# A change to a kernel

A Trainium2 kernel in Tile for eight cores. Each change is traced through the code before it is run; then its result is given, and at the end why.

## The inputs

From the reference program:

~~~python
D_MODEL = 1024
BATCH = 1
SEQ = 1024
DEPTH = 1
ATTN_HEADS = 8
HEAD_DIM = 64
KV_GROUPS = 2
HEADS_PER_GROUP = ATTN_HEADS // KV_GROUPS
ATTN_DIM = ATTN_HEADS * HEAD_DIM
KV_DIM = KV_GROUPS * HEAD_DIM
N_NSA_BRANCHES = 3
CMP_BLOCK = 32
CMP_STRIDE = 16
CMP_HIDDEN = 2 * HEAD_DIM
SLC_BLOCK = 64
N_SELECT = 16
WINDOW = 512
Q_BLOCK = 64
FORCE_BONUS = 1000.0
RWKV_HEADS = 8
RWKV_HEAD_DIM = 64
RWKV_DIM = RWKV_HEADS * RWKV_HEAD_DIM
W_LORA = 64
A_LORA = 64
G_LORA = 128
RWKV_MIX_DIM = 3 * RWKV_DIM + W_LORA + A_LORA + G_LORA
N_BRANCHES = 2
D_FF = 4 * D_MODEL
NSA_DIM = ATTN_DIM + 6 * KV_DIM + N_NSA_BRANCHES * ATTN_HEADS
PROJ_DIM = NSA_DIM + RWKV_MIX_DIM + N_BRANCHES * D_MODEL
RMS_EPS = 1e-6
GN_EPS = 64e-5
NEG_INF = -1e30
kernel_name = "nsa_rwkv7_gated_hybrid"
~~~

The reference program's inputs, by name, type and shape, before any split over the cores:

~~~text
x: bfloat16 [1, 1024, 1024]
mix_norm: bfloat16 [1, 1024]
w_in: bfloat16 [1, 1024, 5144]
q_gain: bfloat16 [1, 64]
k_gain: bfloat16 [1, 3, 64]
cmp_pos: bfloat16 [1, 2, 32, 64]
cmp_w1: bfloat16 [1, 2, 2048, 128]
cmp_w2: bfloat16 [1, 2, 128, 64]
w_attn_branch: bfloat16 [1, 512, 1024]
tok_mix: bfloat16 [1, 1792]
w0: bfloat16 [1, 512]
w_lora_up: bfloat16 [1, 64, 512]
a0: bfloat16 [1, 512]
a_lora_up: bfloat16 [1, 64, 512]
g_lora_up: bfloat16 [1, 128, 512]
k_k: bfloat16 [1, 512]
k_a: bfloat16 [1, 512]
r_k: bfloat16 [1, 8, 64]
ln_x_w: bfloat16 [1, 512]
ln_x_b: bfloat16 [1, 512]
w_rwkv_branch: bfloat16 [1, 512, 1024]
w_out: bfloat16 [1, 1024, 1024]
ffn_norm: bfloat16 [1, 1024]
w_ffn_up: bfloat16 [1, 1024, 4096]
w_ffn_down: bfloat16 [1, 4096, 1024]
~~~

## The kernel

This version passes the check below. Parts that the changes do not touch are left out, as marked.

~~~python
import contextlib
import math
import ml_dtypes
import numpy as np
import concourse.bass as bass
from concourse import mybir
ALL = ("core_a", "core_b", "hbm")
F32 = mybir.dt.float32
BF16 = mybir.dt.bfloat16
F16 = mybir.dt.float16
ACT = mybir.ActivationFunctionType
ALU = mybir.AluOpType
AX = mybir.AxisListType
GROUP = [list(range(8))]
NEG = -1.0e30
DECAY = math.exp(-0.5)
SMALL_M = -1.0e7
def input_shard_spec():
    return {
        "x": (None, ALL, None),
        "w_lora_up": (None, None, ALL),
        "a_lora_up": (None, None, ALL),
# ... lines 23 to 31 left out
def _constants():
# ... lines 33 to 68 left out
    off, o = {}, 0
    for k in names:
        off[k] = (o, c[k].shape[1])
        o += c[k].shape[1]
    return np.concatenate([c[k] for k in names], 1).astype(ml_dtypes.bfloat16), off
def kernel(tc, ins, outs):
    nc = tc.nc
    out = outs[0]
    PE, V, A, G, SY = nc.tensor, nc.vector, nc.scalar, nc.gpsimd, nc.sync
    def mm(o, l, r, start=True, stop=True):
        return PE.matmul(o, lhsT=l, rhs=r, start=start, stop=stop, skip_group_check=True)
    pid = nc.partition_id()
    cdata, coff = _constants()
    ctab = nc.inline_tensor(cdata, name="ctab")
    st = contextlib.ExitStack()
    with st:
        cp = st.enter_context(tc.tile_pool(name="cp", bufs=1))
        bg = st.enter_context(tc.tile_pool(name="bg", bufs=4))
        ps2 = st.enter_context(tc.tile_pool(name="ps2", bufs=4, space=bass.MemoryType.PSUM))
        ps1 = st.enter_context(tc.tile_pool(name="ps1", bufs=3, space=bass.MemoryType.PSUM))
        pso = st.enter_context(tc.tile_pool(name="pso", bufs=1, space=bass.MemoryType.PSUM))
        wks = contextlib.ExitStack()
        wk = wks.enter_context(tc.tile_pool(name="wk", bufs=1))
        def PO(shape, dt=F32):
            return pso.tile(shape, dt, tag="po", name="po")
        NOSYNC = mybir.DependencyInfo(mybir.DependencyClass.NoSync, mybir.DependencyReason.DATA)
        tabs = [[], []]
        def tab(n, inst):
            if n:
                for e in tabs[0]:
                    tc.add_manual_dep(inst.ins, e.ins.name, NOSYNC, reason="table order")
            else:
                tabs[0].append(inst)
            return inst
        def P1(shape, dt=F32):
            return ps1.tile(shape, dt, tag="p1", name="p1")
        def P2(shape, dt=F32):
            return ps2.tile(shape, dt, tag="p2", name="p2")
        def T(name, shape, dt, pool=None):
            return (pool or cp).tile(shape, dt, name=name)
        A.preload_act_table_set("abs_reciprocal_sqrt_and_small")
        w_in = ins["w_in"][0]
        ph1 = contextlib.ExitStack()
        phL = contextlib.ExitStack()
        pL = phL.enter_context(tc.tile_pool(name="phL", bufs=1, side="right"))
        p1p = ph1.enter_context(tc.tile_pool(name="ph1", bufs=1))
        xo = T("xo", [128, 1024], BF16)
        SY.dma_start(out=xo[:], in_=ins["x"][0])
        mnb = T("mnb", [128, 8], BF16)
        A.dma_start(out=mnb[:], in_=ins["mix_norm"][0].rearrange("(k p) -> p k", p=128))
        cst = T("cst", [128, cdata.shape[1]], BF16)
        A.dma_start(out=cst[:, 0:256], in_=ctab[:, 0:256])
        lw = T("lw", [128, 64], BF16)
        A.dma_start(out=lw[0:64, :], in_=ins["w_lora_up"][0])
        A.dma_start(out=lw[64:128, :], in_=ins["a_lora_up"][0])
        lg = T("lg", [128, 64], BF16)
        A.dma_start(out=lg[:], in_=ins["g_lora_up"][0])
        def C(k):
            o, n = coff[k]
            return cst[:, o:o + n]
        mkt = T("mkt", [1, 8], F32)
        marks = []
        SYNC = mybir.DependencyInfo(mybir.DependencyClass.Sync, mybir.DependencyReason.DATA)
        def mark():
            trig = [i for i in nc.cur_bb.bb.instructions if "HostgenTrigger" in type(i).__name__ or "HostgenTrigger" in str(i)][-1]
            with tc.issue_after(trig):
                m = G.memset(mkt[:, len(marks):len(marks) + 1], 0.0)
            marks.append(m)
        def hold(dma):
            tc.add_manual_dep(dma.ins, marks[-1].ins.name, SYNC, reason="after the exchange")
        wv = w_in.rearrange("(kt p) c -> p kt c", p=128)
        wL = p1p.tile([128, 8, 256], BF16, name="wL", tag="wL")
        SY.dma_start(out=wL[:], in_=wv[:, :, 2840:3096])
        wR = p1p.tile([128, 8, 256], BF16, name="wR", tag="wR")
        for j in (1, 0, 2):
            SY.dma_start(out=wR[:, :, 64 * j:64 * j + 64], in_=wv[:, :, bass.ds(pid * 64 + 1304 + 512 * j, 64)])
        SY.dma_start(out=wR[:, :, 192:256], in_=wv[:, :, bass.ds(pid * 64, 64)])
        def col(ap):
            return ap.rearrange("(p o) -> p o", o=1)
        lo64 = slice(0, 64)
        NV = 40
        vb = T("vb", [128, NV], BF16)
        vf = T("vf", [128, NV], F32)
        w2 = T("w2", [128, 2, 64], BF16)
        pos = T("pos", [32, 2, 64], BF16)
        rows = T("rows", [128, 3, 64], BF16)
        mnf = T("mnf", [128, 8], F32)
        epst = T("epst", [128, 4], F32)
        V.memset(epst[:, 0:1], 1e-6)
        V.memset(epst[:, 1:2], -0.5)
        V.memset(epst[:, 2:3], 8.0 * math.log(2.0))
        V.tensor_copy(out=mnf[:], in_=mnb[:])
        q3 = [T("q%d" % b, [128, 1024], F16) for b in range(3)]
        ksT = T("ksT", [128, 1024], F16)
        kwT = T("kwT", [128, 1024], F16)
        kcT = T("kcT", [128, 64], F16)
        mu = ins["tok_mix"][0]
        SY.dma_start(out=vb[lo64, 22:24], in_=ins["k_gain"][0, 1:3].rearrange("a c -> c a"))
        SY.dma_start(out=vb[64:128, 21:22], in_=col(ins["q_gain"][0]))
        SY.dma_start(out=vb[lo64, 16:19], in_=mu[0:1536].rearrange("(j c) -> c j", c=512)[bass.ds(pid * 64, 64), :])
        def vec(j, r=slice(0, 128)):
            return vf[r, j:j + 1]
        def rsqrt(o, i):
            G.tensor_tensor(out=o, in0=i, in1=epst[0:i.shape[0], 1:2].to_broadcast(list(i.shape)), op=ALU.pow)
        zt = T("zt", [128, 128], BF16)
        id2 = T("id2", [128, 128], BF16)
        identh = T("identh", [128, 128], F16)
        V.tensor_copy(out=identh[:], in_=C("ident"))
        onesh = T("onesh", [128, 128], F16)
        ssq = T("ssq", [128, 2], F32)
        scr = p1p.tile([128, 1024], BF16, name="scr", tag="scr")
        A.activation(scr[:], xo[:], ACT.Square, accum_out=ssq[:, 0:1])
        ssq_ = tab(0, A.activation(ssq[:, 1:2], ssq[:, 0:1], ACT.Abs_reciprocal_sqrt, scale=1.0 / 1024, bias=epst[:, 0:1]))
        with tc.issue_after(ssq_.ins):
            ld = A.dma_start
            ld(out=vb[:, 19:21], in_=mu[1536:1792].rearrange("(k p) -> p k", p=128))
            for j, k in enumerate(["w0", "a0", "k_k", "k_a"]):
                ld(out=vb[lo64, 24 + j:25 + j], in_=col(ins[k][0]))
            ld(out=vb[lo64, 28:29], in_=col(ins["r_k"][0].flatten()))
        dg = T("dg", [128, 128], F16, p1p)
        V.tensor_scalar(out=dg[:], in0=C("ident"), scalar1=ssq[:, 1:2], scalar2=None, op0=ALU.mult)
        uo = [T("uo%d" % h, [128, 4, 128], F16, p1p) for h in range(2)]
        wKV = p1p.tile([128, 8, 768], BF16, name="wKV", tag="wKV")
        sqk_ = T("sqk_", [128, 256], F16, p1p)
        rsk = T("rsk", [128, 256], F32, p1p)
        gk = T("gk", [128, 2, 3, 128], F16, pL)
        lo_ = T("lo_", [128, 2, 128], F16, p1p)
        kvR = T("kvR", [128, 8, 2, 3, 128], F16, pL)
        w1 = T("w1", [128, 2, 16, 128], BF16, pL)
        wG = T("wG", [128, 8, 260], BF16, pL)
        uT = [pL.tile([128, 8, 4, 128], F16, name="uT%d" % h, tag="uT%d" % h) for h in range(2)]
        for h in range(2):
            pt = P1([128, 4, 128])
            for k in range(4):
                mm(pt[:, k, :], xo[:, (4 * h + k) * 128:(4 * h + k + 1) * 128], dg[:])
            uo_ = V.tensor_tensor(out=uo[h][:], in0=pt[:], in1=mnf[:, 4 * h:4 * h + 4].unsqueeze(2).to_broadcast([128, 4, 128]), op=ALU.mult)
            with tc.collective(replica_groups=GROUP, shared_outs=[uT[h][:]], sems=1, stream="u%d" % h) as cc:
                (rv,) = cc.sems
                cc.remote_dma_broadcast_einops(uT[h][:], uo[h][:], remote_sem=rv, repeat="R p k t -> S p R k t")
                cc.wait_inc(rv, 16, acquire=[uT[h][:]])
        with tc.issue_after(uo_.ins):
            gv = nc.vector.partition_id() // 4
            gvt = T("gvt", [1, 1], F32)
            V.tensor_copy(out=gvt[:], in_=epst[0:1, bass.ds(gv, 1)])
            V.tensor_copy(out=onesh[:], in_=C("blockones"))
            V.memset(zt[:], 0.0)
# ... lines 215 to 234 left out
        with tc.issue_after(uo_.ins):
# ... lines 236 to 240 left out
            V.tensor_copy(out=vf[:, 22:24], in_=vb[:, 22:24])
            V.tensor_scalar(out=vf[:, 29:34], in0=vb[:, 16:21], scalar1=-1.0, scalar2=1.0, op0=ALU.mult, op1=ALU.add)
            V.tensor_scalar(out=vf[:, 34:36], in0=vb[:, 24:26], scalar1=0.5, scalar2=None, op0=ALU.mult)
            V.tensor_scalar(out=vf[:, 36:37], in0=vb[:, 27:28], scalar1=0.5, scalar2=None, op0=ALU.mult)
            V.tensor_scalar(out=vf[:, 37:38], in0=vb[:, 27:28], scalar1=-0.5, scalar2=1.0, op0=ALU.mult, op1=ALU.add)
            V.tensor_scalar(out=vf[64:128, 38:39], in0=vb[64:128, 21:22], scalar1=0.125, scalar2=None, op0=ALU.mult)
        hold(SY.dma_start(out=wKV[:], in_=wv[:, :, 512:1280]))
# ... lines 248 to 264 left out
        def proj(c0):
            p = [P2([128, 512]) for _ in range(2)]
            for kh in range(2):
                for h in range(2):
                    for kt in range(4 * kh, 4 * kh + 4):
                        mm(p[h][:], wR[:, kt, c0:c0 + 128],
                           uT[kh][:, 4 * h:4 * h + 4, kt % 4, :], kt == 0, kt == 7)
            return p
# ... lines 273 to 276 left out
        def mixup(j, nm):
            s = psh[nm]
            G.memset(s[0:64, 0:2], 0.0)
            V.tensor_copy(out=s[64:128, 1:2], in_=s[0:64, 513:514])
            m = T("m_" + nm, [128, 512], F16, wk)
            V.tensor_scalar(out=m[:], in0=s[:, 2:514], scalar1=vec(29 + j), scalar2=None, op0=ALU.mult)
            V.scalar_tensor_tensor(out=m[:], in0=s[:, 1:513], scalar=vec(16 + j), in1=m[:], op0=ALU.mult, op1=ALU.add)
            mix[nm] = m
        p0 = proj(0)
        def evac(nm, p, r):
            for h in range(2):
                A.activation(psh[nm][64 * h:64 * h + 64, 2:514], p[h][r, :], ACT.Copy)
        evac("k", p0, slice(64, 128))
        mixup(1, "k")
        sq = T("sqk", [128, 512], BF16, wk)
        A.activation(sq[:], mix["k"][:], ACT.Square, scale=vec(26))
        pk = P1([128, 512])
        mm(pk[:], C("blockones"), sq[:])
        rn = T("rn", [128, 512], F32, wk)
        V.tensor_scalar(out=rn[:], in0=pk[:], scalar1=1e-24, scalar2=None, op0=ALU.max)
        tab(0, A.activation(rn[:], rn[:], ACT.Abs_reciprocal_sqrt))
        lm = []
        def lomix(j):
            m = wk.tile([128, 1024], F16, name="ml%d" % j, tag="ml%d" % j)
            V.tensor_scalar(out=m[:], in0=lor[:, j, 2:1026], scalar1=vec(32 + j), scalar2=None, op0=ALU.mult)
            V.scalar_tensor_tensor(out=m[:], in0=lor[:, j, 1:1025], scalar=vec(19 + j), in1=m[:], op0=ALU.mult, op1=ALU.add)
            lm.append(m)
        lomix(0)
        p = proj(128)
# ... lines 306 to 311 left out
        sq = p1p.tile([128, 1024], F16, name="sqq", tag="scr")
        for h in range(2):
            A.activation(sq[rq, 512 * h:512 * h + 512], p[h][rq, :], ACT.Square, scale=0.125)
        rs_t = p1p.tile([128, 1024], F32, name="rs_t", tag="wL")
        for h in range(2):
            pm = P1([128, 512])
            mm(pm[rq, :], onesh[rq, rq], sq[rq, 512 * h:512 * h + 512])
            tab(0, A.activation(rs_t[rq, 512 * h:512 * h + 512], pm[rq, :], ACT.Abs_reciprocal_sqrt, bias=epst[rq, 0:1]))
        A.activation(sqk_[:], pk4[:, 0:2].rearrange("p g t -> p (g t)"), ACT.Square, scale=0.125)
        pm = P1([128, 256])
        mm(pm[:], onesh[:], sqk_[:])
        tab(0, A.activation(rsk[:], pm[:], ACT.Abs_reciprocal_sqrt, bias=epst[:, 0:1]))
        pvv = P1([128, 2, 2, 64])
        for kt in range(8):
            mm(pvv[:], uo[kt // 4][:, kt % 4, :], w5[:, kt, 1:3, 1, :, :], kt == 0, kt == 7)
        tab(1, A.activation(lm[0][0:64, :], lm[0][0:64, :], ACT.Tanh))
        za, aa = T("zw", [128, 512], F32, wk), T("za", [128, 512], F16, wk)
        for j, dst in enumerate((za, aa)):
            pz = P1([128, 512])
            r = slice(64 * j, 64 * j + 64)
            for h in range(2):
                mm(pz[64 * h:64 * h + 64, :], lw[r, :], lm[0][r, 512 * h:512 * h + 512])
            tab(1, A.activation(dst[:], pz[:], ACT.Tanh, scale=0.5, bias=vec(34 + j)))
        for a_ in range(2):
            ra = slice(64 * a_, 64 * a_ + 64)
# ... lines 337 to 352 left out
        kvP = [wk.tile([128, 1024], F16, name="kvP%d" % c, tag="ml0" if c else "kvP") for c in range(2)]
# ... lines 354 to 356 left out
        def sel_first():
            return V.tensor_copy(out=t8(ksT[0:64, :]), in_=own(slice(0, 64), 0))
        def sel_rest():
            l = [V.tensor_copy(out=t8(kwT[0:64, :]), in_=own(slice(64, 128), 0))]
            for c in range(2):
                a, b = slice(64 * c, 64 * c + 64), slice(64 - 64 * c, 128 - 64 * c)
                l.append(V.tensor_copy(out=t8(kvP[c][a, :]), in_=own(a, 1)))
                l.append(V.tensor_copy(out=kvP[c][b, 0:1008], in_=kvP[c][a, 16:1024]))
            l.append(V.tensor_copy(out=vt[:, :, :, 0:64], in_=own(slice(0, 128), 2).rearrange("p r (a c) -> p r a c", a=2)))
            return l
        ldc = wk.tile([128, 4, 129], F32, name="ldc", tag="d1")
        V.memset(ldc[:, :, 0:1], 0.0)
        v3 = lambda t: t[:].rearrange("p (a b) -> p a b", a=4)
        f2 = lambda t: t[:].rearrange("p a b -> p (a b)")
        V.tensor_scalar(out=ldc[:, :, 1:129], in0=v3(za), scalar1=-0.5 * DECAY, scalar2=-0.5 * DECAY, op0=ALU.mult, op1=ALU.add)
        cm = wk.tile([128, 4, 129], F32, name="cm", tag="d0")
        V.memset(cm[:], 1.0)
        V.memset(cm[:, :, 0:1], 0.0)
        L = wk.tile([128, 4, 129], F32, name="L", tag="d2")
        anc_s = V.tensor_tensor_scan(out=f2(L), data0=f2(cm), data1=f2(ldc), initial=0.0, op0=ALU.mult, op1=ALU.add)
        lmid = T("lmid", [128, 4, 1], F32, wk)
        V.tensor_copy(out=lmid[:], in_=L[:, :, 64:65])
        V.tensor_tensor(out=L[:], in0=L[:], in1=lmid[:].to_broadcast([128, 4, 129]), op=ALU.subtract)
        Ep, En = wk.tile([128, 4, 129], F32, name="Ep", tag="d0"), wk.tile([128, 4, 129], F32, name="En", tag="d1")[:, :, 0:128]
        tab(1, A.activation(Ep[:], L[:], ACT.Exp))
        tab(1, A.activation(En, L[:, :, 1:129], ACT.Exp, scale=-1.0))
        lomix(1)
        for h in range(2):
# ... lines 385 to 392 left out
        V.tensor_copy(out=lm2[:, 0:3], in_=lmid[:, 1:4, 0])
        V.tensor_copy(out=lm2[0:64, 3:4], in_=lmid[64:128, 0, :])
        V.tensor_tensor(out=fc[:], in0=lm2[:], in1=L[:, :, 128], op=ALU.add)
        anc_a = tab(1, A.activation(fc[:], fc[:], ACT.Exp))
        gts = T("gts", [128, 8, 3], F32)
        sgs = T("sgs", [128, 8, 2, 128], F16, pL)
        def gate(b):
            for h in range(2):
                hs4 = slice(4 * h, 4 * h + 4)
                p = P2([128, 4, 128])
                for kt in range(8):
                    mm(p[:], wG[:, kt, 128 * b:128 * b + 128], uT[kt // 4][:, hs4, kt % 4, :], kt == 0, kt == 7)
                sg_ = tab(1, A.activation(sgs[:, hs4, b, :], p[:], ACT.Tanh, scale=0.5))
                tc.add_manual_dep(sg_.ins, anc_a.ins.name, NOSYNC, reason="decay first")
        gate(0)
        gate(1)
        pt = PO([128, 8, 3])
        for i in range(8):
            for kt in range(8):
                mm(pt[:, i, :], uT[kt // 4][:, i, kt % 4, :], wG[:, kt, 256:259], kt == 0, kt == 7)
        tab(1, A.activation(gts[:], pt[:], ACT.Tanh, scale=0.5))
        sg = T("sg", [128, 8, 2, 128], F16)
        with tc.collective(replica_groups=GROUP, shared_outs=[sg[:]], sems=1, stream="g") as cc:
            (rv,) = cc.sems
            cc.remote_dma_broadcast_einops(sg[:], sgs[:], remote_sem=rv, rearrange="R p S b t -> S p R b t")
            cc.wait_inc(rv, 16, acquire=[sg[:]])
        mark()
        tail = False
        def wload(src, pool=None):
            t_ = (pool or bg).tile([128, 8, 1024], BF16, tag="big", name="big")
            d_ = SY.dma_start(out=t_[:], in_=src)
            if tail or pool is None:
                hold(d_)
            if tail:
                tc.add_manual_dep(d_.ins, m_b.ins.name, SYNC, reason="after the exchange")
            return t_
        kt8 = lambda ap: ap.rearrange("(kt p) c -> p kt c", p=128)
        wab = bg.tile([128, 8, 1024], BF16, tag="big", name="big")
        hold(SY.dma_start(out=wab[:, 0:4, :], in_=kt8(ins["w_attn_branch"][0])))
        hold(SY.dma_start(out=wab[:, 4:8, :], in_=kt8(ins["w_rwkv_branch"][0])))
        wo = wload(kt8(ins["w_out"][0]))
        up_src = lambda j: kt8(ins["w_ffn_up"][0])[:, :, 1024 * j:1024 * j + 1024]
        dn_src = lambda j: kt8(ins["w_ffn_down"][0][1024 * j:1024 * j + 1024, :])
        wup = [wload(up_src(j)) for j in range(2)]
        tab(1, A.activation(lm[1][:], lm[1][:], ACT.Tanh, scale=0.5))
        V.tensor_scalar(out=lm[1][:], in0=lm[1][:], scalar1=0.5, scalar2=0.5, op0=ALU.mult, op1=ALU.add)
        gT = T("gT", [128, 8, 64], F16, wk)
        pg = P1([128, 8, 64])
        for i in range(8):
            mm(pg[:, i, :], lm[1][:, i * 128:(i + 1) * 128], lg[:])
        A.activation(gT[:], pg[:], ACT.Copy)
        ph1.close()
        ph2 = contextlib.ExitStack()
        rk = ph2.enter_context(tc.tile_pool(name="rk", bufs=1, reuse_waits="tile"))
        pha = contextlib.ExitStack()
        ident = C("ident")
        def R(name, shape, dt):
            return rk.tile(shape, dt, name=name)
        rec = [T("rec%d" % b, [128, 8, 64], BF16) for b in range(2)]
        def a2a(dst, src, stream):
            with tc.collective(replica_groups=GROUP, shared_outs=[dst[:]], sems=1, stream=stream) as cc:
                (rv,) = cc.sems
                inc = cc.remote_dma_broadcast_einops(dst[:], src[:], remote_sem=rv, rearrange="R p S f -> S p R f")
                cc.wait_inc(rv, 16, acquire=[dst[:]])
        yTs = {}
        def branch_t(b, pool):
            pt = pool([128, 4, 128], BF16)
            rv = rec[b][:].rearrange("p a b -> p (a b)")
            for k in range(4):
                tr = PE.transpose(pt[:, k, :], rv[:, 128 * k:128 * k + 128], ident)
            yT = T("yT%d" % b, [128, 4, 128], BF16)
            yTs[b] = yT
            return tr, V.tensor_copy(out=yT[:], in_=pt[:])
        def branch(b, pool):
            yT = yTs[b]
            w = 4 if b else 2
            for m0 in range(0, 8, w):
                p = pool([128, w, 128])
# ... lines 471 to 474 left out
                if b:
                    V.scalar_tensor_tensor(out=mg1[:, ms, :], in0=sg[:, ms, 1, :], scalar=1.0, in1=p[:], op0=ALU.add, op1=ALU.mult)
                else:
                    mg0 = tl.tile([128, 2, 128], BF16, name="mg0", tag="mg0", bufs=2)
                    V.scalar_tensor_tensor(out=mg0[:], in0=sg[:, ms, 0, :], scalar=1.0, in1=p[:], op0=ALU.add, op1=ALU.mult)
                    V.tensor_tensor(out=mT[:, ms, :], in0=mg0[:], in1=mg1[:, ms, :], op=ALU.add)
            return last
        kk = rn
        V.scalar_tensor_tensor(out=kk[:], in0=mix["k"][:], scalar=vec(26), in1=rn[:], op0=ALU.mult, op1=ALU.mult)
        km = R("km", [128, 512], F16)
        sa = R("sa", [128, 512], F32)
        V.tensor_scalar(out=km[:], in0=aa[:], scalar1=vec(36), scalar2=vec(37), op0=ALU.mult, op1=ALU.add)
        V.tensor_tensor(out=km[:], in0=km[:], in1=mix["k"][:], op=ALU.mult)
        AR = R("AR", [128, 4, 2, 128], BF16)
        V.scalar_tensor_tensor(out=sa[:], in0=aa[:], scalar=1.0, in1=kk[:], op0=ALU.add, op1=ALU.mult)
        V.scalar_tensor_tensor(out=AR[:, :, 0, :], in0=v3(kk), scalar=-1.0, in1=Ep[:, :, 0:128], op0=ALU.mult, op1=ALU.mult)
        Bt = R("Bt", [128, 4, 128], BF16)
        V.scalar_tensor_tensor(out=Bt[:], in0=v3(sa), scalar=0.5, in1=En, op0=ALU.mult, op1=ALU.mult)
        V.tensor_tensor(out=AR[:, :, 1, :], in0=v3(mix["r"]), in1=Ep[:, :, 1:129], op=ALU.mult)
# ... lines 494 to 499 left out
        G.tensor_scalar(out=rr[:], in0=mix["r"][:], scalar1=vec(28), scalar2=None, op0=ALU.mult)
        G.tensor_tensor(out=f2(rkb), in0=km[:], in1=rr[:], op=ALU.mult)
        kvs = [sel_first()]
        amask = C("amask").rearrange("p (a b) -> p a b", a=2)
        AM = R("AM", [128, 8, 4, 128], BF16)
        lev = C("levels").rearrange("p (l t) -> p l t", l=6)
        X = rk.tile([128, 8, 128], F16, name="X")
        XT = rk.tile([128, 8, 128], F16, name="XT")
        tb = lambda ap, n: ap.unsqueeze(1).to_broadcast([128, n, ap.shape[-1]])
        def y1():
            t_ = rk.tile([128, 8, 128], F16, name="Y1", tag="Y1", bufs=2)
            G.memset(t_[:], 0.0)
            return t_
        Y1s = [y1(), y1()]
        amask2 = C("amask").unsqueeze(1).to_broadcast([128, 2, 256])
        def apair(W, g):
            ps = [P2([128, 2, 256]) for h in range(2)]
            for j in range(2):
                for h in range(2):
                    r = slice(64 * h, 64 * h + 64)
                    mm(ps[h][:, j, :], W[r, 2 * g + j, :], AR[r, 2 * g + j, :, :].rearrange("p a b -> p (a b)"))
            return ps
        def apart(t, g, h, a):
            return t[:, 4 * g:4 * g + 4].rearrange("p (j h) a b -> p h j (a b)", h=2)[:, h, :, 128 * a:128 * a + 256]
        for g in range(2):
            gs = slice(4 * g, 4 * g + 4)
            pas = apair(Bt, g)
            for h in range(2):
                am_ = V.tensor_tensor(out=apart(AM, g, h, 0), in0=pas[h][:], in1=amask2, op=ALU.mult)
                for k_ in kvs:
                    tc.add_manual_dep(am_.ins, k_.ins.name, NOSYNC, reason="keys first")
        xs = []
        for g in range(2):
            gs = slice(4 * g, 4 * g + 4)
            V.tensor_tensor(out=XT[:, gs], in0=AM[:, gs, 0, :], in1=tb(C("level0"), 4), op=ALU.mult)
            xs.append(V.tensor_tensor(out=XT[:, gs], in0=XT[:, gs], in1=tb(identh[:], 4), op=ALU.add))
            px = P1([128, 4, 128], F16)
            for c in range(4):
                PE.transpose(px[:, c, :], XT[:, 4 * g + c, :], identh[:])
            xs.append(A.activation(X[:, gs], px[:], ACT.Copy))
        NLs = [pL.tile([128, 4, 8, 128], BF16, name="NLa", tag="uT0"), pL.tile([128, 2, 8, 128], BF16, name="NLb", tag="uT1")]
        NL = lambda l, c: NLs[l // 5][:, (l - 1) % 4, c, :]
        nls = []
        for l in range(1, 7):
            for g in range(2):
                gs = slice(4 * g, 4 * g + 4)
                nl_ = V.tensor_tensor(out=NL(l, gs), in0=AM[:, gs, 0, :], in1=tb(lev[:, l - 1, :], 4), op=ALU.mult)
                if l == 1:
                    xs.append(nl_)
        for i_ in sel_rest():
            for e in xs:
                tc.add_manual_dep(i_.ins, e.ins.name, NOSYNC, reason="chunk matrices first")
# ... lines 552 to 558 left out
        def level(l):
            b = 1 << l
            Y1 = Y1s[l - 1] if l < 3 else y1()
            half = lambda t, c, o: t[:, c, :].rearrange("p (n e b) -> p n e b", e=2, b=b)[:, :, o, :]
            halves = lambda t, gs, o: t[:, gs, :].rearrange("p c (n e b) -> p (c n) e b", e=2, b=b)[:, :, o, :]
            pk_ = lambda p: p.rearrange("p c (n b) -> p (c n) b", b=b)
            pc_ = lambda p, c: p[:, c, :].rearrange("p (n b) -> p n b", b=b)
            for g in range(2):
# ... lines 567 to 582 left out
                if l < 6:
                    A.activation(halves(X, gs, 0), pk_(p2), ACT.Copy)
                newts.append(newt)
        newts = []
        level(1)
        vb16 = R("vb16", [128, 512], BF16)
        G.tensor_copy(out=vb16[:], in_=mix["v"][:])
        TM = {}
        for nm, src in (("K", lambda j: Kt[:, j, :]), ("B", lambda j: Bt[:, j, :]),
# ... lines 592 to 596 left out
            if nm == "A":
                TM["AAV"] = R("AAV", [128, 8, 2, 64], BF16)
                V.tensor_copy(out=TM["AAV"][:, :, 0, :], in_=pv)
            else:
                TM[nm] = R("tm" + nm, [128, 8, 64], BF16)
                A.activation(TM[nm][:], pv, ACT.Copy)
        AAV = TM["AAV"]
# ... lines 604 to 612 left out
        V.tensor_copy(out=bon[:], in_=pb[:])
# ... lines 614 to 620 left out
        GH = R("GH", [128, 8, 2, 64], BF16)
        for g in range(2):
# ... lines 623 to 626 left out
            if g:
                A.activation(gho, ghi, ACT.Copy)
            else:
                V.tensor_copy(out=gho, in_=ghi)
        pQ, pP, pR = P1([128, 4, 64]), P1([128, 4, 64]), P1([128, 4, 128])
        cr = lambda m: (slice(64 * (m % 2), 64 * (m % 2) + 64), m // 2)
        ct = lambda c: (slice(64 * (c // 4), 64 * (c // 4) + 64), c % 4)
        for c in range(8):
            r, j = cr(c)
            mm(pQ[r, j, :], TM["K"][:, c, :], TM["Vc"][:, c, :], True, False)
            mm(pQ[r, j, :], TM["B"][:, c, :], GH[:, c, 1, :], False, True)
        mm(pP[:], ident, C("eye64").unsqueeze(1).to_broadcast([128, 4, 64]), True, False)
        for c in range(8):
            r, j = cr(c)
# ... lines 641 to 645 left out
        fQ = R("fQ", [128, 4, 64], F32)
        V.tensor_tensor(out=fQ[:], in0=pQ[:], in1=fc[:].unsqueeze(2).to_broadcast([128, 4, 64]), op=ALU.mult)
        PT = R("PT", [128, 4, 64], BF16)
        A.activation(PT[:], pP[:], ACT.Copy)
        RG = R("RG", [128, 4, 128], BF16)
        A.activation(RG[:], pR[:], ACT.Copy)
        bc = lambda t, n=8: t.unsqueeze(2).to_broadcast([128, n, 64])
        row8 = lambda k: rows[:, k, :].unsqueeze(1).to_broadcast([128, 8, 64])
        wg = R("wg", [128, 8, 64], F16)
        G.tensor_tensor(out=wg[:], in0=gT[:], in1=row8(1), op=ALU.mult)
        bv = wk.tile([128, 8, 64], F32, name="bv", tag="d2")
        th = lambda t: t.rearrange("p (j h) f -> p h j f", h=2)
        G.tensor_tensor(out=bv[:].rearrange("p (h j) f -> p h j f", h=2), in0=th(TM["V"][:]), in1=th(bc(bon[:])), op=ALU.mult)
        G.tensor_tensor(out=bv[:], in0=bv[:], in1=row8(2), op=ALU.add)
        G.tensor_tensor(out=bv[:], in0=bv[:], in1=gT[:], op=ALU.mult)
        yc = wk.tile([128, 8, 64], F32, name="yc", tag="d0")
        ysq = wk.tile([128, 8, 64], F32, name="ysq", tag="d1")
        var = R("var", [128, 8], F32)
        ybb = R("ybb", [128, 8, 64], BF16)
        def out_half(h):
            r = slice(64 * h, 64 * h + 64)
            py = P1([128, 4, 64])
            for j in range(4):
                m = 2 * j + h
                mm(py[:, j, :], AM[:, m, 1, :], GH[:, m, 1, :], True, False)
                mm(py[:, j, :], AM[:, m, 3, :], TM["Vc"][:, m, :], False, m == 0)
                if m:
                    mm(py[:, j, :], RG[r, j, :], Z[r, j, :], False, True)
            g = slice(4 * h, 4 * h + 4)
            A.activation(ysq[:, g], py[:], ACT.Square)
            V.tensor_tensor(out=yc[:, g], in0=py[:], in1=wg[:, g], op=ALU.mult)
            V.tensor_reduce(out=var[:, g], in_=ysq[:, g], axis=AX.X, op=ALU.add)
            V.tensor_scalar(out=var[:, g], in0=var[:, g], scalar1=1.0 / 64, scalar2=64e-5, op0=ALU.mult, op1=ALU.add)
            rsqrt(var[:, g], var[:, g])
            V.tensor_tensor(out=yc[:, g], in0=yc[:, g], in1=bc(var[:, g], 4), op=ALU.mult)
            V.tensor_tensor(out=ybb[:, g], in0=yc[:, g], in1=bv[:, g], op=ALU.add)
        Z = R("Z", [128, 4, 64], BF16)
        G.memset(Z[0:64, 0, :], 0.0)
        for c in range(7):
            r, j = ct(c)
            r2, j2 = ct(c + 1)
            if c == 0:
                V.tensor_copy(out=Z[r2, j2, :], in_=fQ[r, j, :])
                continue
            pz = P1([128, 64])
            mm(pz[r, :], PT[r, j, :], Z[r, j, :])
            V.scalar_tensor_tensor(out=Z[r2, j2, :], in0=pz[r, :], scalar=fc[r, j:j + 1], in1=fQ[r, j, :],
                                   op0=ALU.mult, op1=ALU.add)
            if c == 4:
                out_half(0)
        out_half(1)
        a2a(rec[1], ybb, "b")
        mark()
        m_b = marks[-1]
        kcmp = T("kcmp", [64, 64], F16)
        vc1 = T("vc1", [64, 65], F16)
        V.memset(vc1[:], 0.0)
        V.memset(vc1[:, 64:65], 1.0)
        V.memset(kcmp[:], 0.0)
        hid = T("hid", [128, 2, 63], F16)
        hb = T("hb", [128, 2], F32)
        posP = T("posP", [128, 2, 16], BF16)
        pp = PO([128, 32], BF16)
        PE.transpose(pp[:], pos[:].rearrange("j c d -> j (c d)"), C("ident")[0:32, 0:32])
        for c in range(2):
            a = slice(64 * c, 64 * c + 64)
            for e in range(2):
                f = (e + c) % 2
                V.tensor_copy(out=posP[64 * f:64 * f + 64, c], in_=pp[a, 16 * e:16 * e + 16])
        ph = PO([128, 2, 64])
        for c in range(2):
            kvw = kvP[c][:].rearrange("p (n s) -> p s n", s=16)
            pc_ = ph[:, c, :]
            for j in range(16):
                mm(pc_[:, 0:63], w1[:, c, j, :], kvw[:, j, 0:63], j == 0, j == 15)
            for j in range(16):
                mm(pc_[:, 63:64], w1[:, c, j, :], posP[:, c, j:j + 1], j == 0, j == 15)
            V.tensor_copy(out=hb[:, c:c + 1], in_=pc_[:, 63:64])
            h0 = T("h0%d" % c, [128, 63], F32, wk)
            h1 = T("h1%d" % c, [128, 63], F32, wk)
            V.tensor_scalar(out=h0[:], in0=pc_[:, 0:63], scalar1=hb[:, c:c + 1], scalar2=None, op0=ALU.add)
            V.scalar_tensor_tensor(out=h1[:], in0=h0[:], scalar=0.044715, in1=h0[:], op0=ALU.mult, op1=ALU.mult)
            V.scalar_tensor_tensor(out=h1[:], in0=h1[:], scalar=1.0, in1=h0[:], op0=ALU.add, op1=ALU.mult)
            tab(1, A.activation(h1[:], h1[:], ACT.Tanh, scale=math.sqrt(2.0 / math.pi)))
            V.scalar_tensor_tensor(out=hid[:, c, :], in0=h1[:], scalar=1.0, in1=h0[:], op0=ALU.add, op1=ALU.mult)
        phL.close()
        bg2 = st.enter_context(tc.tile_pool(name="bg2", bufs=2, side="right", reuse_waits="tile"))
        at = pha.enter_context(tc.tile_pool(name="at", bufs=1, side="right", reuse_waits="tile"))
        wup += [wload(up_src(j), bg2) for j in (2, 3)]
        mx = T("mx", [128, 3, 8, 2], F32)
        V.memset(mx[:], NEG)
        m2 = T("m2", [128, 3, 8, 2], F16)
        mr = T("mr", [128, 3, 8], F32)
        def finish_max(b, hh=(0, 1), pool=PO):
            hs = slice(4 * hh[0], 4 * hh[-1] + 4)
            V.scalar_tensor_tensor(out=mr[:, b, hs], in0=mx[:, b, hs, 0], scalar=SMALL_M, in1=mx[:, b, hs, 1], op0=ALU.max, op1=ALU.max)
            V.tensor_scalar(out=m2[:, b, hs, 0], in0=mr[:, b, hs], scalar1=-1.0 / 256, scalar2=None, op0=ALU.mult)
            V.scalar_tensor_tensor(out=m2[:, b, hs, 1], in0=mr[:, b, hs], scalar=-1.0 / 256, in1=m2[:, b, hs, 0], op0=ALU.mult, op1=ALU.subtract)
            for h in hh:
                p = pool([128, 512])
                for i in range(4):
                    mm(p[64:66, i * 128:(i + 1) * 128], m2[:, b, 4 * h + i, :], identh[:])
                A.activation(q3[b][64:66, 512 * h:512 * h + 512], p[64:66, :], ACT.Copy)
        def max_slc(i):
            qi = q3[1][:, i * 128:(i + 1) * 128]
            w = (i + 1) * 128
            for n in range(0, w, 512):
                e = min(n + 512, w)
                p = P2([128, 512])
                mm(p[:, 0:e - n], qi, ksT[:, n:e])
                if e == w:
                    mm(p[:, e - n - 128:e - n], ident, C("diag_qk"), False, True)
                V.tensor_reduce(out=mx[:, 1, i, n // 512:n // 512 + 1], in_=p[:, 0:e - n], axis=AX.X, op=ALU.max)
        def max_win(i):
            qi = q3[2][:, i * 128:(i + 1) * 128]
            lo = max(0, i - 4)
            n0 = (i + 1 - lo)
            for a0 in range(0, n0, 4):
                a1 = min(a0 + 4, n0)
                w = (a1 - a0) * 128
                p = P2([128, 512])
# ... lines 767 to 769 left out
                if i >= 4 and a0 == 0:
                    mm(p[:, 0:128], ident, C("edge_qk"), False, True)
                V.tensor_reduce(out=mx[:, 2, i, a0 // 4:a0 // 4 + 1], in_=p[:, 0:w], axis=AX.X, op=ALU.max)
        def max_cmp():
            p = PO([128, 8, 64])
            mm(p[:].rearrange("p a b -> p (a b)"), ident, C("cmp_qk"), True, False)
            for i in range(8):
                mm(p[:, i, :], q3[0][:, i * 128:(i + 1) * 128], kcT[:], False, i == 7)
            V.tensor_reduce(out=mx[:, 0, :, 0], in_=p[:], axis=AX.X, op=ALU.max)
        V.tensor_scalar(out=gts[:], in0=gts[:], scalar1=0.5, scalar2=0.5, op0=ALU.mult, op1=ALU.add)
        ya = T("ya", [128, 8, 64], F32, at)
        yab = T("yab", [128, 8, 64], BF16)
        scl = T("scl", [128, 8], F32)
        pts = {}
        def expo(b, j, h):
            p = P2([128, 512])
            if b == 0:
# ... lines 787 to 789 left out
                pt = at.tile([128, 512], F16, name="ptc%d" % h, tag="pt%d1" % (h + 2))
                ex = A.activation(pt[0:63, :], p[0:63, :], ACT.Exp)
                tc.add_manual_dep(ex.ins, newts[-1].ins.name, NOSYNC, reason="block doubling first")
                lo = 4 * h
            else:
                kT = ksT if b == 1 else kwT
                lo = max(j, 4 * h)
                hi = min(8 if b == 1 else j + 5, 4 * h + 4)
                w = (hi - lo) * 128
                mm(p[:, 0:w], kT[:, j * 128:(j + 1) * 128], q3[b][:, lo * 128:hi * 128])
# ... lines 800 to 804 left out
                pt = at.tile([128, wt], F16, name="pt%d%d" % (j, h), tag="pt%d%d" % (j, h))
                ex = A.activation(pt[:, 0:w], p[:, 0:w], ACT.Exp)
                tc.add_manual_dep(ex.ins, newts[-1].ins.name, NOSYNC, reason="block doubling first")
            pts[b, j, h] = (pt, lo)
        def weigh(b, g, first, last, pool=P1):
            po = pool([128, 4, 65])
            lead = None
            for i4 in range(4):
                i = 4 * g + i4
                js = [0] if b == 0 else range(0 if b == 1 else max(0, i - 4), i + 1)
                for j in js:
                    pt, lo = pts[b, j, g]
                    cs = slice((i - lo) * 128, (i - lo) * 128 + 128)
                    if b == 0:
                        m_ = mm(po[:, i4, :], pt[0:63, cs], vc1[0:63, :])
                    else:
                        m_ = mm(po[:, i4, :], pt[:, cs], vt[:, j, b - 1, :], j == js[0], j == i)
                    lead = lead or m_
            gs = slice(4 * g, 4 * g + 4)
            sc = at.tile([128, 4, 1], F32, name="sc", tag="sc", bufs=4)
            V.tensor_scalar(out=sc[:], in0=po[:, :, 64:65], scalar1=1e-30, scalar2=None, op0=ALU.max)
            V.reciprocal(out=sc[:], in_=sc[:])
            V.tensor_tensor(out=sc[:], in0=sc[:], in1=gts[:, gs, b:b + 1], op=ALU.mult)
            scb = sc[:].to_broadcast([128, 4, 64])
            if first:
                V.tensor_tensor(out=ya[:, gs, :], in0=po[:, :, 0:64], in1=scb, op=ALU.mult)
            else:
                tmp = at.tile([128, 4, 64], F32, name="tmp", tag="tmp", bufs=2)
                V.tensor_tensor(out=tmp[:], in0=po[:, :, 0:64], in1=scb, op=ALU.mult)
                dst, eng = (yab, V) if last else (ya, G)
                eng.tensor_tensor(out=dst[:, gs, :], in0=ya[:, gs, :], in1=tmp[:], op=ALU.add)
            return lead
        pc = PO([64, 2, 64])
        for c in range(2):
            mm(pc[0:63, c, :], hid[:, c, :], w2[:, c, :])
        kf = T("kf", [64, 64], F32)
        sk = T("sk", [64, 2], F32)
        V.tensor_scalar(out=kf[0:63, :], in0=pc[0:63, 0, :], scalar1=0.5, scalar2=None, op0=ALU.mult)
        V.tensor_scalar(out=vc1[0:63, 0:64], in0=pc[0:63, 1, :], scalar1=0.5, scalar2=None, op0=ALU.mult)
        junk = T("junk", [64, 64], F32)
        A.activation(junk[0:63, :], kf[0:63, :], ACT.Square, accum_out=sk[0:63, 0:1])
        V.tensor_scalar(out=sk[0:63, 0:1], in0=sk[0:63, 0:1], scalar1=1.0 / 64, scalar2=1e-6, op0=ALU.mult, op1=ALU.add)
        rsqrt(sk[0:63, 1:2], sk[0:63, 0:1])
        V.scalar_tensor_tensor(out=kcmp[0:63, :], in0=kf[0:63, :], scalar=sk[0:63, 1:2],
                               in1=rows[0:63, 0, :], op0=ALU.mult, op1=ALU.mult)
        pk = PO([64, 64], F16)
        PE.transpose(pk[:], kcmp[:], identh[0:64, 0:64])
        V.tensor_copy(out=kcT[0:64, :], in_=pk[:])
        max_cmp()
        for i in range(8):
            max_slc(i)
        finish_max(1, pool=P2)
        for i in range(4):
            max_win(i)
        finish_max(0)
        for i in range(4):
            max_win(4 + i)
            expo(1, i, 0)
        expo(0, 0, 0)
        expo(0, 0, 1)
        finish_max(2)
        for i in range(8):
            expo(1, i, 1)
            if i == 1:
                weigh(0, 0, True, False, PO)
                weigh(0, 1, True, False, PO)
        weigh(1, 0, False, False)
        for i in range(4):
            expo(2, i, 0)
# ... lines 874 to 879 left out
        tc.add_manual_dep(weigh(2, 1, False, True).ins, tr1.ins.name, NOSYNC, reason="rwkv branch first")
# ... lines 881 to 886 left out
        dn = st.enter_context(tc.tile_pool(name="dn", bufs=1, reuse_waits="tile"))
        tl = st.enter_context(tc.tile_pool(name="tl", bufs=1, reuse_waits="tile"))
        tail = True
        wdn = [wload(dn_src(j), None if j else dn) for j in range(4)]
        def TL(name, shape, dt):
            return tl.tile(shape, dt, name=name)
# ... lines 893 to 901 left out
        for n in range(2):
            z_ = mm(po2[n][:], zt[:], zt[:].unsqueeze(1).to_broadcast([128, 4, 128]), True, False)
            tc.add_manual_dep(z_.ins, (tr0 if n else br1).ins.name, NOSYNC, reason="branches first")
            for m in range(4):
# ... lines 906 to 911 left out
        for n in range(2):
            w = 4
            V.tensor_tensor(out=hT[:, 4 * n:4 * n + w], in0=po2[n][:, 0:w],
                            in1=vf[:, 8 + 4 * n:8 + 4 * n + w].unsqueeze(2).to_broadcast([128, w, 128]), op=ALU.mult)
        for n in range(2):
            ns = slice(512 * n, 512 * n + 512)
            A.activation(x1T[:, 4 * n:4 * n + 4], po2[n][:], ACT.Copy, scale=0.5)
            pt = PO([128, 4, 128], BF16)
            for k in range(4):
                PE.transpose(pt[:, k, :], x1T[:, 4 * n + k, :], ident)
            V.tensor_copy(out=x1[:, ns], in_=pt[:].rearrange("p a b -> p (a b)"))
            A.activation(junk2[:], x1[:, ns], ACT.Square, accum_out=hs[:, n:n + 1])
        V.tensor_tensor(out=hs[:, 2:3], in0=hs[:, 0:1], in1=hs[:, 1:2], op=ALU.add)
        V.tensor_scalar(out=hs[:, 2:3], in0=hs[:, 2:3], scalar1=1.0 / 1024, scalar2=1e-6, op0=ALU.mult, op1=ALU.add)
        V.reciprocal(out=hs[:, 3:4], in_=hs[:, 2:3])
        act = TL("act", [128, 32, 128], BF16)
        for f4 in range(8):
# ... lines 929 to 935 left out
            rl = tl.tile([128, 4, 128], F32, name="rl", tag="rl", bufs=2)
# ... lines 937 to 939 left out
        for n, nw in enumerate((320, 320, 256, 128)):
# ... lines 941 to 945 left out
            for k in range(32):
                mm(p[:], act[:, k, :], wdn[k // 8][:, k % 8, ns], k == 0, k == 31)
            V.scalar_tensor_tensor(out=fo[:], in0=p[:], scalar=hs[:, 3:4], in1=x1[:, ns], op0=ALU.mult, op1=ALU.add)
            with tc.collective(replica_groups=GROUP, shared_outs=[ev[:]], sems=1, stream="f%d" % n) as cc:
                (rv,) = cc.sems
# ... lines 951 to 954 left out
~~~

## The check

Each version is built for the chip and then run in the instruction-level simulator with its race detector on. The run must end, and the outputs must be finite and agree with the reference within bounds. A version can fail by a data race, a semaphore race, a deadlock, NaN or inf, wrong values, a read of memory that it has not written, or a refusal by the build. The simulator fills memory that was never written with NaN and refuses most reads of bytes that still belong to an earlier tile. Tile gives a tile its slot at its first write; tiles of one tag take their slots in the order in which the code first writes them, while other ready work may be reordered; a deadlock over slots is found when the kernel is built. The race detector takes semaphore waits and drains, with what follows from them, as order. Queue order serves between TensorE's matmuls and transposes, except in the row-tile case below; on another engine it does not order a compute instruction's write after an earlier compute instruction's read, whatever the distance. It also counts as data races, when nothing orders them, two engines on one PSUM bank and 32-partition quadrant, reads included; two matmuls from different row tiles of one tiling mode into one bank and quadrant; and two Pool instructions in which different Q7 cores both read or both write the same 16 partitions, the cores being counted from each operand's start partition. A wait on an engine's compute instruction covers its earlier compute instructions. Most reads of SBUF or PSUM bytes last written under another tensor's name are refused, padding included.

## Change 1, to the kernel above

~~~diff
--- before.py
+++ after.py
@@ -92,13 +92,11 @@
         def PO(shape, dt=F32):
             return pso.tile(shape, dt, tag="po", name="po")
         NOSYNC = mybir.DependencyInfo(mybir.DependencyClass.NoSync, mybir.DependencyReason.DATA)
-        tabs = [[], []]
+        tabs = [[], [], []]
         def tab(n, inst):
-            if n:
-                for e in tabs[0]:
-                    tc.add_manual_dep(inst.ins, e.ins.name, NOSYNC, reason="table order")
-            else:
-                tabs[0].append(inst)
+            for e in sum(tabs[:n], []):
+                tc.add_manual_dep(inst.ins, e.ins.name, NOSYNC, reason="table order")
+            tabs[n].append(inst)
             return inst
         def P1(shape, dt=F32):
             return ps1.tile(shape, dt, tag="p1", name="p1")
@@ -156,7 +154,7 @@
         epst = T("epst", [128, 4], F32)
         V.memset(epst[:, 0:1], 1e-6)
         V.memset(epst[:, 1:2], -0.5)
-        V.memset(epst[:, 2:3], 8.0 * math.log(2.0))
+        V.memset(epst[:, 3:4], 64e-5)
         V.tensor_copy(out=mnf[:], in_=mnb[:])
         q3 = [T("q%d" % b, [128, 1024], F16) for b in range(3)]
         ksT = T("ksT", [128, 1024], F16)
@@ -168,8 +166,6 @@
         SY.dma_start(out=vb[lo64, 16:19], in_=mu[0:1536].rearrange("(j c) -> c j", c=512)[bass.ds(pid * 64, 64), :])
         def vec(j, r=slice(0, 128)):
             return vf[r, j:j + 1]
-        def rsqrt(o, i):
-            G.tensor_tensor(out=o, in0=i, in1=epst[0:i.shape[0], 1:2].to_broadcast(list(i.shape)), op=ALU.pow)
         zt = T("zt", [128, 128], BF16)
         id2 = T("id2", [128, 128], BF16)
         identh = T("identh", [128, 128], F16)
@@ -436,6 +432,10 @@
         wup = [wload(up_src(j)) for j in range(2)]
         tab(1, A.activation(lm[1][:], lm[1][:], ACT.Tanh, scale=0.5))
         V.tensor_scalar(out=lm[1][:], in0=lm[1][:], scalar1=0.5, scalar2=0.5, op0=ALU.mult, op1=ALU.add)
+        pre = A.preload_act_table_set("natural_log_exp_and_others")
+        for e in tabs[1]:
+            tc.add_manual_dep(pre.ins, e.ins.name, NOSYNC, reason="table order")
+        tabs[2].append(pre)
         gT = T("gT", [128, 8, 64], F16, wk)
         pg = P1([128, 8, 64])
         for i in range(8):
@@ -675,8 +675,8 @@
             A.activation(ysq[:, g], py[:], ACT.Square)
             V.tensor_tensor(out=yc[:, g], in0=py[:], in1=wg[:, g], op=ALU.mult)
             V.tensor_reduce(out=var[:, g], in_=ysq[:, g], axis=AX.X, op=ALU.add)
-            V.tensor_scalar(out=var[:, g], in0=var[:, g], scalar1=1.0 / 64, scalar2=64e-5, op0=ALU.mult, op1=ALU.add)
-            rsqrt(var[:, g], var[:, g])
+            A.activation(var[:, g], var[:, g], ACT.Ln, scale=1.0 / 64, bias=epst[:, 3:4])
+            A.activation(var[:, g], var[:, g], ACT.Exp, scale=-0.5)
             V.tensor_tensor(out=yc[:, g], in0=yc[:, g], in1=bc(var[:, g], 4), op=ALU.mult)
             V.tensor_tensor(out=ybb[:, g], in0=yc[:, g], in1=bv[:, g], op=ALU.add)
         Z = R("Z", [128, 4, 64], BF16)
@@ -726,8 +726,12 @@
             V.tensor_scalar(out=h0[:], in0=pc_[:, 0:63], scalar1=hb[:, c:c + 1], scalar2=None, op0=ALU.add)
             V.scalar_tensor_tensor(out=h1[:], in0=h0[:], scalar=0.044715, in1=h0[:], op0=ALU.mult, op1=ALU.mult)
             V.scalar_tensor_tensor(out=h1[:], in0=h1[:], scalar=1.0, in1=h0[:], op0=ALU.add, op1=ALU.mult)
-            tab(1, A.activation(h1[:], h1[:], ACT.Tanh, scale=math.sqrt(2.0 / math.pi)))
-            V.scalar_tensor_tensor(out=hid[:, c, :], in0=h1[:], scalar=1.0, in1=h0[:], op0=ALU.add, op1=ALU.mult)
+            V.tensor_scalar(out=h1[:], in0=h1[:], scalar1=-50.0, scalar2=None, op0=ALU.max)
+            e_ = A.activation(h1[:], h1[:], ACT.Exp, scale=-2.0 * math.sqrt(2.0 / math.pi))
+            tc.add_manual_dep(e_.ins, pre.ins.name, NOSYNC, reason="table order")
+            V.tensor_scalar(out=h1[:], in0=h1[:], scalar1=1.0, scalar2=None, op0=ALU.add)
+            V.reciprocal(out=h1[:], in_=h1[:])
+            V.tensor_tensor(out=hid[:, c, :], in0=h1[:], in1=h0[:], op=ALU.mult)
         phL.close()
         bg2 = st.enter_context(tc.tile_pool(name="bg2", bufs=2, side="right", reuse_waits="tile"))
         at = pha.enter_context(tc.tile_pool(name="at", bufs=1, side="right", reuse_waits="tile"))
@@ -839,12 +843,12 @@
             mm(pc[0:63, c, :], hid[:, c, :], w2[:, c, :])
         kf = T("kf", [64, 64], F32)
         sk = T("sk", [64, 2], F32)
-        V.tensor_scalar(out=kf[0:63, :], in0=pc[0:63, 0, :], scalar1=0.5, scalar2=None, op0=ALU.mult)
-        V.tensor_scalar(out=vc1[0:63, 0:64], in0=pc[0:63, 1, :], scalar1=0.5, scalar2=None, op0=ALU.mult)
+        V.tensor_copy(out=kf[0:63, :], in_=pc[0:63, 0, :])
+        V.tensor_copy(out=vc1[0:63, 0:64], in_=pc[0:63, 1, :])
         junk = T("junk", [64, 64], F32)
         A.activation(junk[0:63, :], kf[0:63, :], ACT.Square, accum_out=sk[0:63, 0:1])
-        V.tensor_scalar(out=sk[0:63, 0:1], in0=sk[0:63, 0:1], scalar1=1.0 / 64, scalar2=1e-6, op0=ALU.mult, op1=ALU.add)
-        rsqrt(sk[0:63, 1:2], sk[0:63, 0:1])
+        A.activation(sk[0:63, 1:2], sk[0:63, 0:1], ACT.Ln, scale=1.0 / 64, bias=epst[0:63, 0:1])
+        A.activation(sk[0:63, 1:2], sk[0:63, 1:2], ACT.Exp, scale=-0.5)
         V.scalar_tensor_tensor(out=kcmp[0:63, :], in0=kf[0:63, :], scalar=sk[0:63, 1:2],
                                in1=rows[0:63, 0, :], op0=ALU.mult, op1=ALU.mult)
         pk = PO([64, 64], F16)
~~~

### Trace

1. Diff, in order.
 - `tabs` gains a third list; `tab` loops over `sum(tabs[:n], [])` and always appends.
 - `epst` column 2 loses its memset; column 3 gets 64e-5.
 - Helper `rsqrt` (Pool `pow` on `epst` column 1) goes.
 - After the `lm[1]` Tanh, `pre = A.preload_act_table_set(...)` with NoSync edges to `tabs[1]`.
 - `out_half`: V affine plus Pool pow on `var[:, g]` become ScalarE Ln and Exp.
 - Compression loop: Tanh and one V op become clamp, Exp, add, reciprocal, multiply, on `h1` and `hid`.
 - After `pc`: two 0.5 scalings become copies; the `sk` affine and pow become Ln and Exp.

2. `tab`. For n=0, `tabs[:0]` is empty, so no edges, and the instruction goes into `tabs[0]`, as before. For n=1, `sum(tabs[:1], [])` equals `tabs[0]`, the same edges, and now `tabs[1]` grows too. No printed call uses n=2. `sum` builds a fresh list, so appending does not disturb the loop, and no instruction gets an edge to itself.

3. `epst` is [128, 4] F32. Which columns are still read? Column 0 is the bias of the `Abs_reciprocal_sqrt` calls and of the new `sk` Ln; `V.memset(epst[:, 0:1], 1e-6)` stays. Column 3 is read by `bias=epst[:, 3:4]`, written on all 128 partitions near the start. The indexed read `epst[0:1, bass.ds(gv, 1)]` has `gv = partition_id() // 4`; cores 0 to 3 give 0, cores 4 to 7 give 1. Column 1 holds -0.5, still set, so `gvt` keeps its values. Column 2 has no printed reader: the printed `expo` Exp calls take no bias. Lines that are left out cannot be checked for column 2 or for `rsqrt`; the printed `rsqrt` calls number two, in `out_half` and for `sk`, and both are replaced.

4. `pre`. Can its edges close a cycle? At that point `tabs[1]` holds the printed Tanh and Exp calls from `lm[0]` through the two `Ep`/`En` Exps, `fc`, the four gate Tanhs, `gts` and `lm[1]`. Every one is written earlier in the code and sits on ScalarE. The gate calls further depend on `anc_a`, also earlier. So the edges run from `pre` backward only. `tabs[2].append(pre)` feeds nobody printed. `pre` has no tile operand, so it takes no slot.

 Does `e_` waiting on `pre` block a slot? `ph = PO(...)` has one slot (`pso` has `bufs=1`). Its earlier users are the `gts` tile `pt` and then `pp`. `pt` is freed by the `gts` Tanh, which is itself in `tabs[1]` and does not need `ph`. `ph` is read only by V ops on `hb` and `h0`, before `e_`, so the slot frees without `e_`. The next PO tile `pc` waits for matmuls on `hid`, and `hid` waits for `e_`, which waits for `pre`, which waits for instructions that need P1, P2 and PO tiles first written earlier. The chain ends at earlier code; no loop forms.

5. Activation tables. `out_half`'s Ln and Exp and the `expo` Exps have no edge to `pre`. Could an Ln meet a set without Ln, and so give a smooth wrong result? The Trainium skill's "ScalarE: Activation LUTs" says a missing function does not fault, but also that a compiler pass puts a load before each activation that needs one. The same page lists exp and ln together in `natural_log_exp_and_others`. An Ln that lands among the Tanhs costs a reload, not a value. The printed Tanhs all precede `pre` by edge, since the only later one, in the compression loop, was removed. Square and Copy are in every set as filler by that page.

6. `out_half`, halves 0 and 1. `var` is [128, 8] F32; `g` is columns 0..3, then 4..7. Before: (sum/64 + 64e-5)^-0.5. After: Ln of `scale * in + bias` gives ln(sum/64 + 64e-5); Exp with scale -0.5 gives the same power. The argument is at least 6.4e-4, so Ln is finite. Operands: SBUF F32 in and out, an immediate scale, and a [128, 1] bias pointer, which the ScalarE page allows.

 Order: V writes `var[:, g]` by `tensor_reduce`; A reads and rewrites it; A reads its own write; V reads it as `bc(var[:, g], 4)`. All are accesses of one tracked tile, so Tile supplies each wait, the ScalarE to ScalarE read-after-write included. The in-place write names the same elements as the read. The Pool step between them has vanished together with its two waits, and no other instruction was ordered through it: `bv` reaches `ybb` by its own tile dependency.

 The bias on `epst` adds a read of a tile written once at the start; no later write of column 3 is printed.

7. Compression loop, c=0 and c=1 alike, with tiles `h0%d`, `h1%d` [128, 63] F32. After the unchanged lines, `h1` holds u = h0(1 + 0.044715 h0²). Old: `hid` = (1 + tanh(k·u))·h0 with k = √(2/π) = 0.79788, halved after `w2`. New: exp(-2k·u), plus 1, reciprocal, times h0, which is h0·sigmoid(2k·u) = h0·(1 + tanh(k·u))/2.

 Is the factor 0.5 taken once only? `hid` now carries it, and both evacuations drop it: `V.tensor_copy(out=kf[0:63, :], ...)` and the `vc1` copy. Since `w2` is linear, `pc` is the old value times 0.5. These two slices of `pc` are the printed consumers of `hid`.

 Overflow: the clamp at -50 makes the largest exponent 2·0.79788·50 = 79.8, and e^79.8 is about 4.5e34, below the F32 limit of 3.4e38. The reciprocal, 2.2e-35, is a normal number. Times h0 it rounds to 0 in the F16 `hid`, as the true value does. For large positive u the Exp gives 0 and the factor 1. No NaN arises.

 The V ops use `h1` in place, whole tile, element for element; the last takes two SBUF inputs, both from partition 0, so in one quadrant. The A write between V ops is covered by Tile's waits on `h1`.

8. The `pc` block. `kf` is F32 and `vc1` F16, both in SBUF; each copy has one PSUM input on V, which is legal. The `vc1` copy overwrites rows 0..62, columns 0..63, after `V.memset(vc1[:], 0.0)`; column 64 keeps its 1.0.

 `sk[0:63, 0:1]` comes from the Square's `accum_out`, and Ln then reads it on the same engine. Is that read ordered? The page on VectorE warns that an unwaited ScalarE accumulator read is stale, but the instruction names `sk` as output, and Tile tracks it; the printed `ssq` pair has the same form, with a wait from the tile history. Ln writes `sk[0:63, 1:2]`, Exp rewrites it, and V reads it as the scalar of `kcmp`. The value is (sum/64 + 1e-6)^-0.5, equal to the old one. Rows 0..62 of `sk` are all written before being read; the bias slice `epst[0:63, 0:1]` matches 63 partitions.

9. Pool side: two G ops disappear and none is added, so no new pair of Pool instructions meets. PSUM: no new bank user; `pc` is still read by V alone, and `py` by the unchanged Square and multiply.

10. Weighing. No printed line shows a fault. The riskiest new access is the ScalarE chain on `var` and `sk` together with its table; it is closed by tile tracking and by the back end's load before each activation. The algebra agrees, the 0.5 moves consistently, and every edge runs backward. What remains is a hidden reader of `epst` column 2, a hidden call of `rsqrt`, or a builder surprise in `pre.ins`. The forecast is a pass.

Verdict before the run: it passes the check (chance of passing: 88 in 100).

### Result

The version passed the check.

## Why change 1 passed

A near version produced NaN or inf:

~~~text
concourse.bass_interp.WorkerFailure: Worker process crashed during simulation: 1 (exit code 1), 2 (exit code 1), 3 (exit code 1), 4 (exit code 1), 6 (exit code 1), 7 (exit code 1), 8 (exit code 1)
Worker 1 raised bass_rust.NonfiniteError: dt.float32@h10_1254_set:[[63, 128], [1, 63]]_acted has 2290 nonfinite elements, 28.39781746031746%
(The other workers' errors are in this exception's `raised`, and on stderr.)
~~~

From that version to this one:

~~~diff
--- before.py
+++ after.py
@@ -727,7 +727,8 @@
             V.scalar_tensor_tensor(out=h1[:], in0=h0[:], scalar=0.044715, in1=h0[:], op0=ALU.mult, op1=ALU.mult)
             V.scalar_tensor_tensor(out=h1[:], in0=h1[:], scalar=1.0, in1=h0[:], op0=ALU.add, op1=ALU.mult)
+            V.tensor_scalar(out=h1[:], in0=h1[:], scalar1=-50.0, scalar2=None, op0=ALU.max)
             e_ = A.activation(h1[:], h1[:], ACT.Exp, scale=-2.0 * math.sqrt(2.0 / math.pi))
             tc.add_manual_dep(e_.ins, pre.ins.name, NOSYNC, reason="table order")
-            V.tensor_scalar(out=h1[:], in0=h1[:], scalar1=1e30, scalar2=1.0, op0=ALU.min, op1=ALU.add)
+            V.tensor_scalar(out=h1[:], in0=h1[:], scalar1=1.0, scalar2=None, op0=ALU.add)
             V.reciprocal(out=h1[:], in_=h1[:])
             V.tensor_tensor(out=hid[:, c, :], in0=h1[:], in1=h0[:], op=ALU.mult)
~~~

The likeliest break was overflow in the compression GELU. The tile `h1` holds u = h0(1 + 0.044715 h0²), and the Exp takes -2·0.79788·u. Float32 overflows near exponent 88.7, so any u below about -55.6 gives inf. `V.tensor_scalar(out=h1[:], in0=h1[:], scalar1=-50.0, scalar2=None, op0=ALU.max)` stands before the Exp and holds the exponent to 79.8, about 4.5e34. Adding 1 and taking the reciprocal stay finite, and the float16 `hid` rounds the product to 0, as the true function does.

The near version had no such line. It clamped afterwards, with `scalar1=1e30, scalar2=1.0, op0=ALU.min, op1=ALU.add`. Its message names float32 `h10` ending in `_acted`: `h1` for c=0, as the Exp wrote it. 2290 of 128·63 = 8064 elements is 28.398 per cent, so large negative u is common in this input. The deciding rule comes from the message: a nonfinite activation result is refused where it is written, so a later `min` is too late. What a chip would do with the late `min` was not run.

The factor 0.5 also holds: `hid` now carries it once, and the two copies out of `pc` no longer apply it.

The trace in hindsight. Step 7 decided it: it put the clamp before the Exp and computed 79.8 and 4.5e34, both of which recount correctly. Step 10 ranked the `var` and `sk` chain as riskiest, while the near run broke at `h1`.

Step 3 says "Column 0 is the bias of the `Abs_reciprocal_sqrt` calls"; of the four printed, three take it, and the `rn` call has no bias. Step 9 says "two G ops disappear"; there were two call sites, but `out_half` runs twice, so three Pool instructions go. Step 5 says "Square and Copy are in every set as filler by that page"; the page names relu, copy, identity and abs as examples of filler and does not name Square there, so for Square the step rests only on the back end's load before each activation that needs one. Step 4 puts every read of `ph` "before `e_`"; the reads for c=1 are written after the `e_` of c=0, though they do not depend on it.

Steps 3 and 10 left open a hidden reader of `epst` column 2 and a hidden `rsqrt` call. The pass settles that no leftover call breaks the build and that no column 2 read spoils the simulated result.

To carry over. When a Tanh is rewritten through Exp, bound the Exp's argument from its input range before the instruction, since this simulator refuses the nonfinite result at the activation's write, and count where any constant factor moved.
